# A change to a kernel

A Trainium2 kernel in raw Bass. Each change is traced through the code before it is run; then its result is given, and at the end why.

## The inputs

From the reference program:

~~~python
D_MODEL = 1024
BATCH = 1
SEQ = 2048
DEPTH = 1
DEC_BATCH = 1
DEC_SEQ = 64
PAST_LEN = 4096
CHUNK = 64
D_MIX = D_MODEL
ATTN_HEADS = 8
ATTN_KV_HEADS = 2
HEAD_DIM = 64
ATTN_GROUP = ATTN_HEADS // ATTN_KV_HEADS
ATTN_DIM = ATTN_HEADS * HEAD_DIM
KV_DIM = ATTN_KV_HEADS * HEAD_DIM
WINDOW = 128
GLA_HEADS = 4
GLA_DK = 32
GLA_DV = 64
GLA_KDIM = GLA_HEADS * GLA_DK
GLA_VDIM = GLA_HEADS * GLA_DV
GLA_LOWRANK = 16
GLA_TAU = 16.0
CONV_DIM = D_MIX - ATTN_DIM - GLA_VDIM
CONV_WIDTH = 31
NORM_EPS = 1e-6
NEG_INF = -1e30
IN_SPLITS = (ATTN_DIM, KV_DIM, KV_DIM, ATTN_DIM,
             GLA_KDIM, GLA_KDIM, GLA_VDIM, GLA_VDIM, GLA_LOWRANK,
             CONV_DIM, CONV_DIM, CONV_DIM)
IN_COLS = 2832
kernel_name = 'hybrid_streaming_encoder_step'
_drawn_inputs = setup_inputs
def setup_inputs(seed: int = 0) -> dict:
    key = jax.random.key(seed)
    ks = jax.random.split(key, 24)
    f32 = jnp.float32
    nrm = lambda k, shape, scale: jax.random.normal(k, shape, f32) * scale
    win_rows = min(WINDOW, PAST_LEN)
    return {
        'x_prompt': nrm(ks[0], (BATCH, SEQ, D_MODEL), 1.0),
        'x_sample': nrm(ks[1], (DEC_BATCH, DEC_SEQ, D_MODEL), 1.0),
        'cache_k': nrm(ks[2], (DEPTH, DEC_BATCH, win_rows, ATTN_KV_HEADS, HEAD_DIM), 1.0),
        'cache_v': nrm(ks[3], (DEPTH, DEC_BATCH, win_rows, ATTN_KV_HEADS, HEAD_DIM), 0.5),
        'state_gla': nrm(ks[4], (DEPTH, DEC_BATCH, GLA_HEADS, GLA_DK, GLA_DV), 0.5),
        'state_conv': nrm(ks[5], (DEPTH, DEC_BATCH, CONV_WIDTH - 1, CONV_DIM), 0.5),
        'norm_gain': 1.0 + nrm(ks[6], (DEPTH, D_MODEL), 0.05),
        'w_in': nrm(ks[7], (DEPTH, D_MODEL, IN_COLS), D_MODEL ** -0.5),
        'q_norm_gain': 1.0 + nrm(ks[8], (DEPTH, HEAD_DIM), 0.05),
        'k_norm_gain': 1.0 + nrm(ks[9], (DEPTH, HEAD_DIM), 0.05),
        'attn_sinks': nrm(ks[10], (DEPTH, ATTN_HEADS), 0.5),
        'gla_w_gate_up': nrm(ks[11], (DEPTH, GLA_LOWRANK, GLA_KDIM), GLA_LOWRANK ** -0.5),
        'gla_b_gate': nrm(ks[12], (DEPTH, GLA_KDIM), 0.1),
        'gla_norm_gain': 1.0 + nrm(ks[13], (DEPTH, GLA_DV), 0.05),
        'conv_w': nrm(ks[14], (DEPTH, CONV_WIDTH, CONV_DIM), CONV_WIDTH ** -0.5),
        'conv_b': nrm(ks[15], (DEPTH, CONV_DIM), 0.02),
        'conv_ln_gain': 1.0 + nrm(ks[16], (DEPTH, CONV_DIM), 0.05),
        'conv_ln_bias': nrm(ks[17], (DEPTH, CONV_DIM), 0.02),
        'conv_w_pw': nrm(ks[18], (DEPTH, CONV_DIM, CONV_DIM), CONV_DIM ** -0.5),
        'conv_b_pw': nrm(ks[19], (DEPTH, CONV_DIM), 0.02),
        'w_out': nrm(ks[20], (DEPTH, D_MIX, D_MODEL), D_MIX ** -0.5),
    }
def setup_inputs(seed=0):
    import zlib
    import numpy as np
    out = dict(_drawn_inputs(seed))
    spreads = {}
    factors = {'q_norm_gain': 23.857,
     'attn_sinks': 57.84,
     'gla_norm_gain': 3.987,
     'conv_b': 8.0,
     'conv_ln_gain': 5.26,
     'conv_ln_bias': 28.061,
     'conv_b_pw': 8.0}
    for name, (base, spread) in spreads.items():
        noise = np.random.default_rng([zlib.crc32(name.encode()), seed]).standard_normal(out[name].shape)
        drawn = base * np.exp(spread * noise) if base else spread * noise
        out[name] = __import__('jax').numpy.asarray(drawn.astype(out[name].dtype))
    for name, factor in factors.items():
        out[name] = (out[name] * factor).astype(out[name].dtype)
    return out
~~~

## The kernel

This version passes the check below. Parts that the changes do not touch are left out, as marked.

~~~python
from contextlib import ExitStack
import numpy as np
import concourse.bass as bass
from concourse import mybir
ALU = mybir.AluOpType
ACT = mybir.ActivationFunctionType
AX = mybir.AxisListType
F32 = mybir.dt.float32
F32R = mybir.dt.float32r
BF16 = mybir.dt.bfloat16
U16 = mybir.dt.uint16
U32 = mybir.dt.uint32
P = 128
D = 1024
KT = D // P
SEQ = 2048
DEC = 64
CHUNK = 64
TILES = SEQ // P + 1
LAST = TILES - 1
HEADS, KVH, HD = 8, 2, 64
GROUP = HEADS // KVH
GH, GK, GV, LR = 4, 32, 64, 16
CW = 31
HIST = CW - 1
CD = 256
CJ = CD // P
EPS = 1e-6
NEG = -1e30
ATT = HEADS * HD
AQ, AKV, AG = (0, 512), (512, 256), (768, 512)
GQK, GVC, GGC, GLR = (1280, 256), (1536, 256), (1792, 256), (2048, 16)
CV, CGL, CG = (2064, 256), (2320, 256), (2576, 256)
CHUNKS_A = [[AQ], [AKV], [AG]]
CHUNKS_B = [[GLR, GQK], [GVC, GGC], [CV, CGL], [CG]]
WIDTH_A = [sum(w for _, w in c) for c in CHUNKS_A]
WIDTH_B = [sum(w for _, w in c) for c in CHUNKS_B]
B_GLR, B_Q, B_K, B_V, B_GG, B_CV, B_CGL, B_CG = 0, 16, 144, 272, 528, 784, 1040, 1296
B_COLS = sum(WIDTH_B)
STAGES = 4
P_DVE, P_ACT = (0, 1, 2, 4, 6), (3, 5, 7)
INS = ["x_prompt", "x_sample", "cache_k", "cache_v", "state_gla", "state_conv", "norm_gain", "w_in",
       "q_norm_gain", "k_norm_gain", "attn_sinks", "gla_w_gate_up", "gla_b_gate", "gla_norm_gain",
       "conv_w", "conv_b", "conv_ln_gain", "conv_ln_bias", "conv_w_pw", "conv_b_pw", "w_out"]
OUTS = [(1, SEQ, D), (1, DEC, D), (1, 1, P, KVH, HD), (1, 1, P, KVH, HD), (1, 1, GH, GK, GV), (1, 1, HIST, CD),
        (1, 1, P, KVH, HD), (1, 1, P, KVH, HD), (1, 1, GH, GK, GV), (1, 1, HIST, CD)]
class Tile:
    def __init__(self, i, c):
        self.i, self.c = i, c
        self.par = c % 2
        self.n = 2 * i + c
        self.half = i + c // 2
        self.fixed = isinstance(self.n, int)
    def __add__(self, k):
        return Tile(self.i, self.c + k)
    def real(self):
        return not self.fixed or 0 <= self.n < TILES
def need(eng, sem, count):
    if isinstance(count, int) and count <= 0:
        return
    eng.wait_ge(sem, count)
def pieces_of(chunks, order):
    out = []
    widths = [sum(w for _, w in c) for c in chunks]
    for n in order:
        for k in range(KT):
            col = (k * widths[n],) if n == 3 else KT * sum(widths[:n]) + k * widths[n]
            out.append(("in", k, chunks[n], col, widths[n]))
    for k in range(4):
        for h in range(2):
            out.append(("out", k, h, W_OUT + k * D + h * 512, 512))
    return out
W_OUT = KT * sum(WIDTH_B[:3])
W_COLS = W_OUT + 4 * D
def build(nc, ins, consts, outs):
# ... lines 76 to 79 left out
    def sb(name, shape, dt=F32, ctx=es):
        return ctx.enter_context(nc.sbuf_tensor(name, shape, dt))
    def sem(name):
        return es.enter_context(nc.semaphore(name))
    with es:
        whi = sb("whi", [P, W_COLS], F32R)
        wlo = sb("wlo", [P, W_COLS], F32R)
        wraw = sb("wraw", [P, STAGES, 512])
        ident = sb("ident", [P, P])
        gain = sb("gain", [P, KT])
# ... lines 90 to 182 left out
        T = [es.enter_context(nc.psum_tensor(f"T{i}", [P, 512], F32)) for i in range(3)]
        J = [es.enter_context(nc.psum_tensor(f"J{i}", [P, 512], F32)) for i in range(3)]
        S = [es.enter_context(nc.psum_tensor(f"S{i}", [P, 512], F32)) for i in range(2)]
        f = lambda t: t.bitcast(F32)
        def weights(col, width):
            if isinstance(col, tuple):
                return w2hi[:, col[0]:col[0] + width], w2lo[:, col[0]:col[0] + width]
            return whi[:, col:col + width], wlo[:, col:col + width]
        class Pass:
            def __init__(self, tag, chunks, order):
                self.order = order
                self.pieces = pieces_of(chunks, order)
                self.widths = [sum(w for _, w in c) for c in chunks]
                self.raw = [sem(f"weights_loaded_{tag}{i}") for i in range(2 * STAGES if tag == "a" else STAGES)]
                self.whi = sem(f"weights_hi_{tag}")
                self.wlo = sem(f"weights_lo_{tag}")
                self.x_loaded = [sem(f"x_loaded_{tag}{i}") for i in range(2)]
                self.x_squared = sem(f"x_squared_{tag}")
                self.x_mean = sem(f"x_mean_{tag}")
                self.x_rinv = sem(f"x_rinv_{tag}")
                self.xn_ready = sem(f"xn_ready_{tag}")
                self.xT_psum = sem(f"xT_psum_{tag}")
                self.xT_hi = sem(f"xT_hi_{tag}")
                self.xT_lo = sem(f"xT_lo_{tag}")
                self.projected = [sem(f"projected_{tag}{i}") for i in range(len(chunks))]
                self.taken = [sem(f"projection_taken_{tag}{i}") for i in range(len(chunks))]
                self.res_loaded = [sem(f"res_loaded_{tag}{i}") for i in range(2)]
                self.y_hi = sem(f"y_hi_{tag}")
                self.y_lo = sem(f"y_lo_{tag}")
                self.out_psum = sem(f"out_psum_{tag}")
                self.out_added = sem(f"out_added_{tag}")
                self.out_stored = [sem(f"out_stored_{tag}{i}") for i in range(2)]
        A, B = Pass("a", CHUNKS_A, (0, 1, 2)), Pass("b", CHUNKS_B, (1, 2, 0, 3))
        first_consts = sem("first_consts")
        consts_a, consts_b, zeros_a, zeros_b = sem("consts_a"), sem("consts_b"), sem("zeros_a"), sem("zeros_b")
        zeros_b1, pool_consts = sem("zeros_b1"), sem("pool_consts")
        v_hi, v_lo = sem("v_hi"), sem("v_lo")
        qkT_psum, qkT_taken = sem("qkT_psum"), sem("qkT_taken")
        gate_psum, gate_tanh, gate_ready = sem("gate_psum"), sem("gate_tanh"), sem("gate_ready")
        s_psum, s_max, s_neg, s_exp = sem("scores_psum"), sem("scores_max"), sem("scores_neg"), sem("scores_exp")
        s_diff, s_esink, s_den, s_rden, p_ready = (sem("sink_diff"), sem("sink_exp"), sem("softmax_den"),
                                                  sem("softmax_rden"), [sem(f"p_ready{i}") for i in range(2)])
        n_step, n_mean, n_rinv, n_hi, n_lo = (sem("qk_norm_step"), sem("qk_mean"), sem("qk_rinv"), sem("qk_hi"),
                                              sem("qk_lo"))
        pt_psum, pt_hi, pt_lo = sem("pT_psum"), sem("pT_hi"), sem("pT_lo")
        o_psum, o_low, o_sum, y_gated = sem("o_psum"), sem("o_low"), sem("o_sum"), sem("y_gated")
        windows_stored = sem("windows_stored")
        c_hi, c_lo, c_psum, c_taken = sem("cache_hi"), sem("cache_lo"), sem("cache_psum"), sem("cache_taken")
        pass_a_done = sem("pass_a_done")
        states_stored, u_stored, dec_ready = sem("states_stored"), sem("u_stored"), sem("dec_ready")
        lr_taken, lr_psum, lr_T = sem("lowrank_taken"), sem("lowrank_psum"), sem("lowrank_T")
        z_psum, z_parts, z_exp, z_ln, la_ready = (sem("gate_logit_psum"), sem("gate_logit_parts"),
                                                 sem("gate_logit_exp"), sem("gate_logit_ln"), sem("log_decay_ready"))
        cum_psum, cum_exp, qk_scaled = sem("decay_sums_psum"), sem("decay_exp"), sem("gla_qk_scaled")
        g_psum, g_T, g_dec = sem("gla_T_psum"), sem("gla_T_taken"), sem("gla_decay")
        a_psum, a_masked, su_psum, go_psum = (sem("gla_scores_psum"), sem("gla_scores_masked"),
                                              sem("gla_state_psum"), sem("gla_o_psum"))
        g_state = sem("gla_state_ready")
        go_sq, go_ss, go_ms, go_r, go_n, go_g = (sem("gla_o_squared"), sem("gla_o_sums"), sem("gla_o_mean"),
                                                sem("gla_o_rinv"), sem("gla_o_normed"), sem("gla_y_ready"))
        th_ready, gates_ready, sg_ready, u_ready = (sem("tanh_ready"), sem("gates_ready"), sem("glu_gate_ready"),
                                                   sem("u_ready"))
        uT_psum, hist_ready, uT_taken, conv_step = (sem("uT_psum"), sem("hist_ready"), sem("uT_taken"),
                                                   sem("conv_step"))
        cT_psum, bn_step, ln_mean, ln_r, cn_ready = (sem("cT_psum"), sem("ln_step"), sem("ln_mean"), sem("ln_rinv"),
                                                    sem("conv_normed"))
        cnT_psum, cl_ready, cth_ready, cs_ready = (sem("cnT_psum"), sem("ln_affine_ready"), sem("conv_tanh"),
                                                  sem("conv_silu"))
        pw_psum, c2_ready, yc_ready, yT_psum = sem("pw_psum"), sem("pw_taken"), sem("conv_y_ready"), sem("yT_psum")
        N_CONSTS_A, N_CONSTS_B = 16 * 6, 16 * (14 + GH)
        B_16, B_17 = 2 * STAGES, 4 * STAGES
        def stage_of(ps, n):
            return n % (2 * STAGES) if ps is A and n < 3 * KT else n % STAGES
        def stage(i):
            return wraw[:, i, :] if i < STAGES else res[(i - STAGES) // 2][:, i % 2 * 512:(i % 2 + 1) * 512]
        def load_weights(eng, ps, first, last):
            for n, (part, k, what, col, width) in list(enumerate(ps.pieces))[first:last]:
                before = [m for m in range(n) if stage_of(ps, m) == stage_of(ps, n)]
                if before:
                    need(eng, ps.wlo, before[-1] + 1)
                rows = slice(k * P, (k + 1) * P)
                dst = stage(stage_of(ps, n))
                if part == "in":
                    at = 0
                    for first, w in what:
                        eng.dma_start(dst[:, at:at + w], io["w_in"][0, rows, first:first + w]).then_inc(
                            ps.raw[stage_of(ps, n)], 16)
                        at += w
                else:
                    r0 = (0 if ps is A else 512) + k * P
                    eng.dma_start(dst, io["w_out"][0, r0:r0 + P, what * 512:(what + 1) * 512]).then_inc(
                        ps.raw[stage_of(ps, n)], 16)
        def raw_counts(ps):
            count, out = [0] * (2 * STAGES), []
            for n, (part, k, what, col, width) in enumerate(ps.pieces):
                count[stage_of(ps, n)] += 16 * (len(what) if part == "in" else 1)
                out.append(count[stage_of(ps, n)])
            return out
        def split_hi(ps, a, b):
            for n, (part, k, what, col, width) in list(enumerate(ps.pieces))[a:b]:
                nc.scalar.wait_ge(ps.raw[stage_of(ps, n)], raw_counts(ps)[n])
                if ps is B and n == 0:
                    nc.scalar.wait_ge(A.projected[2], TILES)
                if ps is B and n == 3 * KT:
                    nc.scalar.wait_ge(windows_stored, 16 * 6)
                if ps is B and part == "out" and k == 0 and what == 0:
                    nc.scalar.wait_ge(A.out_psum, 2 * TILES)
                scale = gain[:, k:k + 1] if part == "in" else 1.0
                nc.scalar.activation(weights(col, width)[0], stage(stage_of(ps, n))[:, 0:width], ACT.Copy,
                                     scale=scale).then_inc(ps.whi, 1)
        def split_lo(ps, a, b):
            for n, (part, k, what, col, width) in list(enumerate(ps.pieces))[a:b]:
                nc.vector.wait_ge(ps.whi, n + 1)
                src = stage(stage_of(ps, n))[:, 0:width]
                hi, lo = weights(col, width)
                if part == "in":
                    nc.vector.scalar_tensor_tensor(lo, src, gain[:, k:k + 1], f(hi), ALU.mult,
                                                   ALU.subtract).then_inc(ps.wlo, 1)
                else:
                    nc.vector.tensor_tensor(lo, src, f(hi), ALU.subtract).then_inc(ps.wlo, 1)
        def x_rows(src_p, src_s, t, cols=slice(0, D)):
            if t.fixed and t.n == LAST:
                return src_s[0, 0:DEC, cols], DEC
            return src_p[0, bass.ds(t.n * P, P), cols], P
        def load_x(ps, t):
            need(nc.sync, ps.xn_ready, t.n - 1)
            src, rows = x_rows(io["x_prompt"], io["x_sample"], t)
            nc.sync.dma_start(xin[t.par][0:rows, :], src).then_inc(ps.x_loaded[t.par], 16)
        def load_res(ps, t):
            need(nc.sync, ps.out_stored[t.par], 32 * t.half)
            if ps is A and t.fixed and t.n == 0:
                nc.sync.wait_ge(ps.wlo, 3 * KT)
            if ps is A:
                src, rows = x_rows(io["x_prompt"], io["x_sample"], t)
            else:
                src, rows = x_rows(yp, ys, t)
            nc.sync.dma_start(res[t.par][0:rows, :], src).then_inc(ps.res_loaded[t.par], 16)
        def store_out(ps, t):
            for h in range(2):
                need(nc.sync, ps.out_added, 2 * t.n + h + 1)
                dst, rows = x_rows(yp, ys, t, slice(h * 512, (h + 1) * 512))
                nc.sync.dma_start(dst, res[t.par][0:rows, h * 512:(h + 1) * 512]).then_inc(
                    ps.out_stored[t.par], 16)
        def norm_square(ps, t):
            nc.scalar.wait_ge(ps.x_loaded[t.par], 16 * (t.half + 1))
            need(nc.scalar, ps.xT_psum, 2 * t.n)
            nc.scalar.activation(xn[:, :], xin[t.par][:, :], ACT.Square, accum_out=ssum[:, :]).then_inc(
                ps.x_squared, 1)
        def norm_rinv(ps, t):
            nc.gpsimd.wait_ge(ps.x_squared, t.n + 1)
            nc.gpsimd.tensor_tensor(msum[:, :], ssum[:, :], eps_d[:, :], ALU.add).then_inc(ps.x_mean, 1)
            nc.gpsimd.wait_ge(ps.x_mean, t.n + 1)
            nc.gpsimd.tensor_tensor(rinv[:, :], msum[:, :], mhalf[:, 0:1], ALU.pow).then_inc(ps.x_rinv, 1)
        def norm_scale(ps, t):
            nc.vector.wait_ge(ps.x_rinv, t.n + 1)
            nc.vector.tensor_scalar(xn[:, :], xin[t.par][:, :], rinv[:, :], D ** 0.5, ALU.mult,
                                    ALU.mult).then_inc(ps.xn_ready, 1)
        def x_bank(ps, t, g):
            early = ps is A or (t.fixed and t.n == 0)
            return T[1 - g if early else g]
        def transpose_x(ps, t, g):
            if g == 0:
                nc.tensor.wait_ge(ps.xn_ready, t.n + 1)
            for j in range(4):
                last = nc.tensor.transpose(x_bank(ps, t, g)[:, j * P:(j + 1) * P],
                                           xn[:, (4 * g + j) * P:(4 * g + j + 1) * P], ident[:, :])
            last.then_inc(ps.xT_psum, 1)
        def split_x_hi(ps, t, g):
            nc.scalar.wait_ge(ps.xT_psum, 2 * t.n + g + 1)
            nc.scalar.activation(xhi[:, 4 * g:4 * g + 4, :], x_bank(ps, t, g)[:, :].rearrange("p (j n) -> p j n", n=P),
                                 ACT.Copy).then_inc(ps.xT_hi, 1)
        def split_x_lo(ps, t, g):
            nc.vector.wait_ge(ps.xT_hi, 2 * t.n + g + 1)
            nc.vector.tensor_tensor(xlo[:, 4 * g:4 * g + 4, :],
                                    x_bank(ps, t, g)[:, :].rearrange("p (j n) -> p j n", n=P), f(xhi[:, 4 * g:4 * g + 4, :]), ALU.subtract).then_inc(ps.xT_lo, 1)
        def project(ps, t, c, bank, half=None):
# ... lines 359 to 372 left out
        def output(ps, t, h, bank):
            if h == 0:
                nc.tensor.wait_ge(ps.y_lo, (t.n + 1) * (2 if ps is A else 1))
            if t.fixed and t.n == 0:
                nc.tensor.wait_ge(ps.wlo, len(ps.pieces))
            for k in range(4):
                col = W_OUT + k * D + h * 512
                hi, lo = weights(col, 512)
                for n, (y, w) in enumerate(((yhi, hi), (yhi, lo), (ylo, hi))):
                    last = nc.tensor.matmul(bank[:, :], y[:, k, :], w, start=(k == 0 and n == 0),
                                            stop=(k == 3 and n == 2))
            last.then_inc(ps.out_psum, 1)
        def add_out(ps, t, h, bank):
            if h == 0:
                nc.vector.wait_ge(ps.res_loaded[t.par], 16 * (t.half + 1))
            nc.vector.wait_ge(ps.out_psum, 2 * t.n + h + 1)
            dst = res[t.par][:, h * 512:(h + 1) * 512]
            nc.vector.tensor_tensor(dst, bank[:, :], dst, ALU.add).then_inc(ps.out_added, 1)
        def over_tiles(eng, body, first=3, last=14):
            for c in range(-2, first):
                body(Tile(0, c))
            with eng.Fori(0, (last - first + 1) // 2) as i:
                body(Tile(i, first))
                body(Tile(i, first + 1))
            for c in range(last + 1, TILES + 1):
                body(Tile(0, c))
        def out_bank(t, h):
            return J[h + 1] if t.fixed and t.n == TILES else J[h]
        B0 = Tile(0, 0)
        def when(t, *steps):
            for s in steps if t.real() else ():
                s(t)
# ... lines 405 to 407 left out
        def _(sp):
# ... lines 409 to 424 left out
            def body_a(t):
# ... lines 426 to 433 left out
                if t.fixed and t.n == LAST - 1:
                    sp.wait_ge(A.xn_ready, TILES)
                    for i in range(2):
                        load_x(B, Tile(0, i))
                if t.fixed and t.n == 1:
# ... lines 439 to 452 left out
                    for h in range(GH):
                        sp.dma_start(sts[h * GK:(h + 1) * GK, h * GV:(h + 1) * GV], io["state_gla"][0, 0, h]).then_inc(
                            consts_b, 16)
                for at, first, last in ((LAST - 2, 0, STAGES), (LAST, STAGES, B_16 + STAGES),
                                        (TILES, B_16 + STAGES, B_17 + STAGES)):
                    if t.fixed and t.n == at:
                        load_weights(sp, B, first, last)
# ... lines 460 to 469 left out
            over_tiles(sp, body_a, 3, 12)
            load_weights(sp, B, B_17 + STAGES, 4 * KT)
            sp.wait_ge(pass_a_done, 4)
            sp.wait_ge(windows_stored, 16 * 6)
            load_weights(sp, B, 4 * KT, len(B.pieces))
            for i in range(2):
                sp.wait_ge(A.out_stored[i], 32 * ((TILES + 1 - i) // 2))
            def body_b(t):
                if t.fixed and t.n == -2:
                    return
                if (t + 3).real():
                    load_x(B, t + 3)
                if t.real():
                    load_res(B, t)
                if t.fixed and t.n in (LAST - 1, LAST):
                    end, dst = (P, pc_o) if t.n == LAST - 1 else (DEC, sc_o)
                    sp.wait_ge(u_ready, t.n + 1)
                    sp.dma_start(dst[0, 0], u[end - HIST:end, :]).then_inc(u_stored, 16)
                    st, dst = (stp, ps_o) if t.n == LAST - 1 else (sts, ss_o)
                    sp.wait_ge(g_state, t.n + 1)
                    for h in range(GH):
                        sp.dma_start(dst[0, 0, h], st[h * GK:(h + 1) * GK, h * GV:(h + 1) * GV]).then_inc(
                            states_stored, 16)
                if (t + -1).real():
                    store_out(B, t + -1)
            over_tiles(sp, body_b, 3, 12)
            for i in range(2):
                sp.wait_ge(B.out_stored[i], 32 * ((TILES + 1 - i) // 2))
            sp.wait_ge(states_stored, 16 * 8)
            sp.wait_ge(u_stored, 16 * 2)
# ... lines 500 to 506 left out
            def body_a(t):
                if not (t.fixed and t.n == -2):
                    when(t + 2, lambda n: norm_rinv(A, n))
                if t.fixed and t.n == LAST:
                    norm_rinv(B, B0)
                n = t + 1
                if n.real():
                    pool.wait_ge(n_step, 5 * n.n + 2)
                    nc.gpsimd.tensor_tensor(qms[:, :], qss[:, :], eps_h[:, 0:10], ALU.add).then_inc(
                        n_mean, 1)
                    pool.wait_ge(n_mean, n.n + 1)
                    nc.gpsimd.tensor_tensor(qr[:, :], qms[:, :], mhalf[:, 0:10], ALU.pow).then_inc(n_rinv, 1)
# ... lines 519 to 525 left out
            def body_b(t):
                p = t + -1
                if p.real():
                    pool.wait_ge(bn_step, 2 * p.n + 2)
                    nc.gpsimd.tensor_tensor(mve[:, :], mv[:, 1:2], eps_1[:, :], ALU.add).then_inc(ln_mean, 1)
                    pool.wait_ge(ln_mean, p.n + 1)
                    nc.gpsimd.tensor_tensor(rs[:, :], mve[:, :], mhalf[:, 0:1], ALU.pow).then_inc(ln_r, 1)
                if not (t.fixed and t.n == -2):
                    when(t + 2, lambda n: norm_rinv(B, n))
                if t.real():
                    pool.wait_ge(go_ss, t.n + 1)
                    nc.gpsimd.tensor_tensor(oms[:, :], oss[:, :], eps_h[:, 0:GH], ALU.add).then_inc(
                        go_ms, 1)
                    pool.wait_ge(go_ms, t.n + 1)
                    nc.gpsimd.tensor_tensor(orr[:, :], oms[:, :], mhalf[:, 0:GH], ALU.pow).then_inc(go_r, 1)
            over_tiles(pool, body_b)
        @block.scalar
        def _(act):
# ... lines 544 to 546 left out
            def body_a(t):
# ... lines 548 to 550 left out
                if t1.real():
                    split_x_hi(A, t1, 1)
                if t.fixed and t.n == TILES:
                    split_x_hi(B, B0, 1)
                if t.fixed and t.n == -1:
                    split_hi(A, KT, 3 * KT)
                if t.real():
                    def qk_taken(n):
                        act.wait_ge(qkT_psum, 3 * t.n + n + 1)
                        src = (T[2], T[1], T[0])[n][:, :].rearrange("p (a b) -> p a b", b=P)
                        if n < 2:
                            dst = qT[:, 4 * n:4 * n + 4, :]
                        else:
                            dst = kT[:, :, :, t.par * P:(t.par + 1) * P].rearrange("p h o n -> p (h o) n")
                        nc.scalar.activation(dst, src, ACT.Copy).then_inc(qkT_taken, 1)
# ... lines 566 to 576 left out
                if t.fixed and t.n == 0:
                    split_hi(A, 3 * KT, 3 * KT + STAGES)
                if t.fixed and t.n == LAST:
                    split_hi(B, 0, STAGES)
                if not (t.fixed and t.n == -2):
                    when(t + 2, lambda n: norm_square(A, n))
                if t.fixed and t.n == LAST:
                    nc.scalar.wait_ge(A.xT_psum, 2 * TILES)
                    norm_square(B, B0)
                if t1.real():
# ... lines 587 to 589 left out
                def exp_scores(n):
                    act.wait_ge(s_neg, 4 * t.n + n + 1)
                    for h in (2 * n, 2 * n + 1):
                        last = nc.scalar.activation(sc[:, h, :], sc[:, h, :], ACT.Exp, bias=nmx[:, h:h + 1],
                                                    accum_out=esum[:, h:h + 1])
                    last.then_inc(s_exp, 1)
                def pT_hi(k):
                    act.wait_ge(pt_psum, 4 * t.n + k + 1)
                    nc.scalar.activation(pthi[:, k % 2, :], T[k % 3][:, :], ACT.Copy).then_inc(pt_hi, 1)
                def o_low_half(g):
                    act.wait_ge(o_psum, 2 * t.n + g + 1)
                    need(act, o_sum, 4 * t.n + 2 * g)
                    nc.scalar.activation(olo[:, :], S[g][HD:P, :], ACT.Copy).then_inc(o_low, 1)
# ... lines 603 to 629 left out
                if t.fixed and t.n == LAST:
                    split_hi(B, STAGES, B_16)
                if t1.real():
                    act.wait_ge(A.projected[2], t1.n + 1)
# ... lines 634 to 644 left out
                if t.fixed and t.n == 0:
                    split_hi(A, 3 * KT + STAGES, len(A.pieces))
                if t.fixed and t.n == TILES:
                    split_hi(B, B_16, B_17)
            def y_hi_half(t, g):
                act.wait_ge(y_gated, 2 * t.n + g + 1)
                need(act, A.out_psum, 2 * t.n)
                nc.scalar.activation(yhi[:, 2 * g:2 * g + 2, :], osum[:, 2 * g:2 * g + 2, :],
                                     ACT.Copy).then_inc(A.y_hi, 1)
            def cache_hi(act):
                for o in range(2):
                    nc.scalar.activation(ckcat[:, :, o, o * HD:(o + 1) * HD],
                                         ckv[:, 0, :].rearrange("p (h d) -> p h d", d=HD), ACT.Copy).then_inc(c_hi, 1)
                nc.scalar.activation(vcat[1][:, :, 0:HD], ckv[:, 1, :].rearrange("p (h d) -> p h d", d=HD),
                                     ACT.Copy).then_inc(c_hi, 1)
                act.wait_ge(c_psum, 1)
                nc.scalar.activation(kT[:, :, :, P:2 * P].rearrange("p h o n -> p (h o) n"),
                                     T[0][:, :].rearrange("p (a b) -> p a b", b=P), ACT.Copy).then_inc(c_taken, 1)
# ... lines 663 to 665 left out
            def body_b(t):
# ... lines 667 to 671 left out
                if t.fixed and t.n == -1:
                    split_hi(B, B_17, 4 * KT)
                if t.real():
                    act.wait_ge(uT_psum, t.n + 1)
# ... lines 676 to 691 left out
                if t.real():
                    if t.fixed and t.n == 0:
                        split_hi(B, 4 * KT + STAGES, len(B.pieces))
                    act.wait_ge(cum_psum, t.n + 1)
                    nc.scalar.activation(ex[:, :, :], S[1][:, :].rearrange("p (a n) -> p a n", n=P),
# ... lines 697 to 722 left out
                if t1.real():
                    if t1.fixed and t1.n == 0:
                        split_hi(B, 4 * KT, 4 * KT + STAGES)
                    act.wait_ge(B.projected[3], t1.n + 1)
                    nc.scalar.activation(braw[t1.par][:, 1296:1552], J[0][:, 0:256], ACT.Copy).then_inc(B.taken[3], 1)
# ... lines 728 to 737 left out
                if t1.real():
                    act.wait_ge(lr_psum, t1.n + 1)
                    nc.scalar.activation(glrT[:, :], S[0][0:LR + 1, 0:P], ACT.Copy).then_inc(lr_T, 1)
            over_tiles(act, body_b)
        @block.vector
        def _(dve):
            for i in range(1):
                nc.vector.memset(f(vcat[1][:, :, :]), 0.0).then_inc(zeros_a, 1)
                nc.vector.memset(f(kT[:, :, :, P:2 * P]), 0.0).then_inc(zeros_a, 1)
                nc.vector.memset(sc[:, :, P:2 * P], NEG).then_inc(zeros_a, 1)
            dve.wait_ge(first_consts, 32)
            norm_scale(A, Tile(0, 0))
            split_lo(A, 0, KT)
            heads = lambda b: b.rearrange("p (h d) -> p h d", d=HD)
            def y_lo_half(t, g):
                dve.wait_ge(A.y_hi, 2 * t.n + g + 1)
                nc.vector.tensor_tensor(ylo[:, 2 * g:2 * g + 2, :], osum[:, 2 * g:2 * g + 2, :],
                                        f(yhi[:, 2 * g:2 * g + 2, :]), ALU.subtract).then_inc(A.y_lo, 1)
            def body_a(t):
                t1, t2 = t + 1, t + 2
                def scores_max(n):
                    for e in range(2):
                        h = 2 * n + e
                        cols = slice(0, P) if t.fixed and t.n == 0 else slice(0, 2 * P)
                        b0 = 0 if t.par else P
                        nc.vector.tensor_tensor_reduce(
                            out=sc[:, h, cols], in0=S[n % 2][:, e * 256:(e + 1) * 256][:, cols],
                            in1=bias[:, h, b0:b0 + 256][:, cols], scale=1.0, scalar=sinks[:, h:h + 1],
                            op0=ALU.add, op1=ALU.max, accum_out=mx[:, h:h + 1]).then_inc(s_max, 1)
                def scores_neg(n):
                    nc.vector.tensor_scalar(nmx[:, 2 * n:2 * n + 2], mx[:, 2 * n:2 * n + 2], -1.0, None,
                                            ALU.mult).then_inc(s_neg, 1)
                if t.fixed and t.n == LAST:
                    dve.wait_ge(c_hi, 3)
                    for o in range(2):
                        nc.vector.tensor_tensor(ckcat[:, :, o, (1 - o) * HD:(2 - o) * HD],
                                                ckv[:, 0, :].rearrange("p (h d) -> p h d", d=HD),
                                                f(ckcat[:, :, o, o * HD:(o + 1) * HD]), ALU.subtract).then_inc(c_lo, 1)
                    nc.vector.tensor_tensor(vcat[1][:, :, HD:P], ckv[:, 1, :].rearrange("p (h d) -> p h d", d=HD),
                                            f(vcat[1][:, :, 0:HD]), ALU.subtract).then_inc(c_lo, 1)
                if t1.real():
                    split_x_lo(A, t1, 1)
                if t.fixed and t.n == TILES:
                    split_x_lo(B, B0, 1)
                if t.fixed and t.n == -1:
                    split_lo(A, KT, 3 * KT)
                    dve.wait_ge(consts_a, N_CONSTS_A)
                if t.real():
                    dve.wait_ge(v_hi, t.n + 1)
                    nc.vector.tensor_tensor(vcat[t.par][:, :, HD:P], heads(raw[:, 640:768]),
                                            f(vcat[t.par][:, :, 0:HD]), ALU.subtract).then_inc(v_lo, 1)
                if (t + -1).real():
                    y_lo_half(t + -1, 1)
                if t.fixed and t.n == 0:
                    split_lo(A, 3 * KT, 3 * KT + STAGES)
                if t.fixed and t.n == LAST:
                    split_lo(B, 0, STAGES)
                if t.fixed and t.n == TILES:
                    split_lo(B, B_16, B_16 + STAGES)
                if t.real():
                    need(dve, pt_psum, 4 * t.n)
                    dve.wait_ge(s_psum, 4 * t.n + 1)
                    dve.wait_ge(gate_tanh, t.n + 1)
                    nc.vector.scalar_tensor_tensor(gth[:, :], gth[:, :], 1.0, T[2][:, :], ALU.add,
                                                   ALU.mult).then_inc(gate_ready, 1)
                    scores_max(0)
                    dve.wait_ge(s_max, 8 * t.n + 2)
                    dve.wait_ge(s_psum, 4 * t.n + 2)
                    scores_neg(0)
                    scores_max(1)
                    dve.wait_ge(s_max, 8 * t.n + 4)
                    scores_neg(1)
                if not (t.fixed and t.n == -2) and t2.real():
                    dve.wait_ge(A.x_rinv, t2.n + 1)
                    need(dve, s_psum, 4 * t.n + 3)
                    norm_scale(A, t2)
                if t.fixed and t.n == LAST:
                    norm_scale(B, B0)
                if t.real():
                    if not t2.real():
                        dve.wait_ge(s_psum, 4 * t.n + 3)
                    scores_max(2)
                    dve.wait_ge(s_max, 8 * t.n + 6)
                    dve.wait_ge(s_psum, 4 * t.n + 4)
                    scores_neg(2)
                    scores_max(3)
                    dve.wait_ge(s_max, 8 * t.n + 8)
                    scores_neg(3)
                    dve.wait_ge(s_neg, 4 * t.n + 4)
                    nc.vector.tensor_tensor(sdif[:, :], sinks[:, :], nmx[:, :], ALU.add).then_inc(s_diff, 1)
                if t1.real():
                    dve.wait_ge(A.taken[1], t1.n + 1)
                    if t1.fixed and t1.n == LAST:
                        dve.wait_ge(windows_stored, 16 * 4)
                    nc.vector.tensor_tensor(qkn[:, :], raw[:, 0:640], raw[:, 0:640], ALU.mult).then_inc(n_step, 1)
                    dve.wait_ge(n_step, 5 * t1.n + 1)
                    nc.vector.tensor_reduce(qss[:, :], qkn[:, :].rearrange("p (h d) -> p h d", d=HD), AX.X,
                                            ALU.add).then_inc(n_step, 1)
                if t.real():
                    dve.wait_ge(s_exp, 4 * t.n + 4)
                    dve.wait_ge(s_esink, t.n + 1)
                    nc.vector.tensor_tensor(den[:, :], esum[:, :], esink[:, :], ALU.add).then_inc(s_den, 1)
                    dve.wait_ge(s_den, t.n + 1)
                    nc.vector.reciprocal(rden[:, :], den[:, :]).then_inc(s_rden, 1)
                    dve.wait_ge(s_rden, t.n + 1)
                    for h in P_DVE:
                        nc.vector.tensor_scalar(sc[:, h, :], sc[:, h, :], rden[:, h:h + 1], None,
                                                ALU.mult).then_inc(p_ready[0], 1)
                if t.fixed and t.n == LAST:
                    split_lo(B, STAGES, B_16)
                def pT_lo(k):
                    dve.wait_ge(pt_hi, 4 * t.n + k + 1)
                    nc.vector.tensor_tensor(ptlo[:, k % 2, :], T[k % 3][:, :], f(pthi[:, k % 2, :]),
                                            ALU.subtract).then_inc(pt_lo, 1)
                def y_half(g):
                    dve.wait_ge(o_low, 2 * t.n + g + 1)
                    for e in range(2):
                        pick = lambda b: b.rearrange("p (j e n) -> p j e n", e=2, n=P)[:, :, e, :]
                        nc.vector.tensor_tensor(osum[e * HD:(e + 1) * HD, 2 * g:2 * g + 2, :],
                                                pick(S[g][0:HD, :]), pick(olo[:, :]), ALU.add).then_inc(o_sum, 1)
                    dve.wait_ge(o_sum, 4 * t.n + 2 * g + 2)
                    nc.vector.scalar_tensor_tensor(osum[:, 2 * g:2 * g + 2, :], osum[:, 2 * g:2 * g + 2, :], 0.5,
                                                   gth[:, 256 * g:256 * g + 256].rearrange("p (j n) -> p j n", n=P),
                                                   ALU.mult, ALU.mult).then_inc(y_gated, 1)
                if t.real():
                    pT_lo(0)
                    pT_lo(1)
                if t1.real():
                    dve.wait_ge(n_rinv, t1.n + 1)
                    nc.vector.tensor_tensor(heads(qkn[:, :]), heads(raw[:, 0:640]),
                                            qr[:, :].unsqueeze(2).to_broadcast([P, 10, HD]),
                                            ALU.mult).then_inc(n_step, 1)
                    dve.wait_ge(n_step, 5 * t1.n + 3)
                    nc.vector.scalar_tensor_tensor(heads(qkn[:, 0:512]), heads(qkn[:, 0:512]), 1.0,
                                                   qkgain[:, 0, :].unsqueeze(1).to_broadcast([P, HEADS, HD]),
                                                   ALU.mult, ALU.mult).then_inc(n_step, 1)
                    nc.vector.scalar_tensor_tensor(heads(qkn[:, 512:640]), heads(qkn[:, 512:640]), HD ** 0.5,
                                                   qkgain[:, 1, :].unsqueeze(1).to_broadcast([P, KVH, HD]),
                                                   ALU.mult, ALU.mult).then_inc(n_step, 1)
                if (t + -1).real():
                    add_out(A, t + -1, 0, out_bank(t, 0))
                if t1.real():
                    dve.wait_ge(n_hi, 3 * t1.n + 3)
                    nc.vector.tensor_tensor(qcat[:, :, HD:P], heads(qkn[:, 0:512]), f(qcat[:, :, 0:HD]),
                                            ALU.subtract).then_inc(n_lo, 1)
                    for o in range(2):
                        nc.vector.tensor_tensor(kcat[:, :, o, (1 - o) * HD:(2 - o) * HD], heads(qkn[:, 512:640]),
                                                f(kcat[:, :, o, o * HD:(o + 1) * HD]), ALU.subtract).then_inc(n_lo, 1)
                if t.real():
                    y_half(0)
                    pT_lo(2)
                    pT_lo(3)
                when(t + 2, lambda n: split_x_lo(A, n, 0))
                if t.fixed and t.n == LAST:
                    split_x_lo(B, B0, 0)
                if t.fixed and t.n == TILES:
                    split_lo(B, B_16 + STAGES, B_17)
                if (t + -1).real():
                    add_out(A, t + -1, 1, out_bank(t, 1))
                if t.real():
                    y_lo_half(t, 0)
                    y_half(1)
                if t.fixed and t.n == 0:
                    split_lo(A, 3 * KT + STAGES, len(A.pieces))
            over_tiles(dve, body_a)
            dve.sem_inc(pass_a_done, 1)
            dve.wait_ge(pass_a_done, 4)
            def body_b(t):
                t1, p = t + 1, t + -1
                r = braw[t.par]
                st = sts if t.fixed and t.n == LAST else stp
                if t.fixed and t.n == -1:
                    split_lo(B, B_17, 4 * KT)
                if t.fixed and t.n == 0:
                    dve.wait_ge(consts_b, N_CONSTS_B)
                    dve.wait_ge(zeros_b, 4)
                if t.real():
                    dve.wait_ge(z_psum, t.n + 1)
                    nc.vector.tensor_scalar(zm[:, :], S[0][:, 0:P], 0.0, None, ALU.min).then_inc(z_parts, 1)
                    dve.wait_ge(z_parts, 2 * t.n + 1)
                    nc.vector.scalar_tensor_tensor(az[:, :], zm[:, :], 2.0, S[0][:, 0:P], ALU.mult,
                                                   ALU.subtract).then_inc(z_parts, 1)
                def ln_stats(p):
                    dve.wait_ge(cT_psum, p.n + 1)
                    nc.vector.bn_stats(bst[:, :], S[0][:, 256:512]).then_inc(bn_step, 1)
                    dve.wait_ge(bn_step, 2 * p.n + 1)
                def ln_scale(p):
                    dve.wait_ge(ln_r, p.n + 1)
                    nc.vector.tensor_scalar(cn[:, :], S[0][:, 256:512], mv[:, 0:1], rs[:, :], ALU.subtract,
                                            ALU.mult).then_inc(cn_ready, 1)
                if p.real() and t.real():
                    ln_stats(p)
                if t.real():
                    if t.fixed and t.n == LAST:
                        nc.vector.tensor_copy(ub[t.par][:, :, 0:HIST], uh[:, :, :]).then_inc(hist_ready, 1)
                    elif t.fixed and t.n == 0:
                        nc.vector.memset(ub[t.par][:, :, 0:HIST], 0.0).then_inc(hist_ready, 1)
                    else:
                        nc.vector.tensor_copy(ub[t.par][:, :, 0:HIST], ub[1 - t.par][:, :, P:P + HIST]).then_inc(
                            hist_ready, 1)
                if p.real() and t.real():
                    nc.vector.bn_aggr(mv[:, :], bst[:, :]).then_inc(bn_step, 1)
                if t.real():
                    dve.wait_ge(uT_taken, t.n + 1)
                    dve.wait_ge(hist_ready, t.n + 1)
                    conv(t, 0, 6)
                    dve.wait_ge(z_ln, t.n + 1)
                    nc.vector.tensor_tensor(zm[:, :], zm[:, :], ez[:, :], ALU.subtract).then_inc(la_ready, 1)
                if p.real() and t.real():
                    ln_scale(p)
                if t.real():
                    conv(t, 6, 20)
# ... lines 950 to 962 left out
                if t.fixed and t.n == -1:
                    split_lo(B, 4 * KT, 4 * KT + STAGES)
                if t.fixed and t.n == 0:
                    split_lo(B, 4 * KT + STAGES, len(B.pieces))
                if p.real():
                    dve.wait_ge(cth_ready, p.n + 1)
# ... lines 969 to 1056 left out
        def _(pe):
            pe.wait_ge(first_consts, 32)
            def body_a(t):
# ... lines 1060 to 1062 left out
                if t1.real():
                    need(pe, pt_lo, 4 * t.n)
                    transpose_x(A, t1, 1)
                if t.fixed and t.n == TILES:
                    pe.wait_ge(pt_lo, 4 * TILES)
                    transpose_x(B, B0, 1)
                    pe.wait_ge(A.out_added, 2 * LAST - 1)
                    project(B, B0, 1, J[0])
                if t.real():
# ... lines 1072 to 1087 left out
                if t1.real():
                    need(pe, A.out_added, 2 * t.n - 2)
                    project(A, t1, 0, J[0], 0)
                if t.real():
# ... lines 1092 to 1104 left out
                def scores(n):
                    if n < 2:
                        need(pe, o_sum, 4 * t.n)
                    else:
                        pe.wait_ge(s_max, 8 * t.n + 2 * (n - 1))
                    for e in range(2):
                        h = 2 * n + e
                        for o in range(2):
                            last = nc.tensor.matmul(S[n % 2][:, e * 256:(e + 1) * 256], qT[:, h, :],
                                                    kT[:, h // GROUP, o, :], start=(o == 0), stop=(o == 1))
                    last.then_inc(s_psum, 1)
# ... lines 1116 to 1119 left out
                if t1.real():
                    need(pe, A.out_added, 2 * t.n - 2)
                    project(A, t1, 1, J[1])
                if t.real():
                    scores(2)
                    scores(3)
                if t1.real():
                    need(pe, A.taken[2], t1.n)
                    project(A, t1, 2, J[2])
                def pT(g, n):
                    bank = T[(2 * g + n) % 3]
                    k = 2 * g + n
                    if k == 2:
                        pe.wait_ge(gate_ready, t.n + 1)
                    if k == 3:
                        pe.wait_ge(pt_lo, 4 * t.n + 1)
                    for j in range(GROUP):
                        h = GROUP * g + j
                        e = 1 if h in P_ACT else 0
                        mine = (P_DVE, P_ACT)[e]
                        pe.wait_ge(p_ready[e], len(mine) * t.n + mine.index(h) + 1)
                        last = nc.tensor.transpose(bank[:, j * P:(j + 1) * P],
                                                   sc[:, GROUP * g + j, n * P:(n + 1) * P], ident[:, :])
                    last.then_inc(pt_psum, 1)
                def pv(g):
                    pe.wait_ge(pt_lo, 4 * t.n + 2 * g + 2)
                    if g == 0:
                        pe.wait_ge(v_lo, t.n + 1)
                    for n in range(2):
                        for m, pt in enumerate((pthi, ptlo)):
                            last = nc.tensor.matmul(S[g][:, :], vcat[n][:, g, :], pt[:, n, :],
                                                    start=(n == 0 and m == 0), stop=(n == 1 and m == 1))
                    last.then_inc(o_psum, 1)
                def out(h):
                    if (t + -1).real():
                        if t1.real():
                            pe.wait_ge(A.taken[h], t1.n + 1)
                        elif h == 0 and not t1.real():
                            need(pe, A.out_added, 2 * t.n - 2)
                        output(A, t + -1, h, out_bank(t, h))
                if t.real():
                    pT(0, 0)
                    pT(0, 1)
                out(0)
                if t.real():
                    pv(0)
                    pT(1, 0)
                    pT(1, 1)
                when(t + 2, lambda n: transpose_x(A, n, 0))
                if t.fixed and t.n == LAST:
                    transpose_x(B, B0, 0)
                out(1)
                if t.real():
                    pv(1)
            over_tiles(pe, body_a)
            pe.sem_inc(pass_a_done, 1)
            pe.wait_ge(pass_a_done, 4)
            def body_b(t):
                t1, p = t + 1, t + -1
                r = braw[t.par]
                st = sts if t.fixed and t.n == LAST else stp
                if t.fixed and t.n == 0:
                    pe.wait_ge(consts_b, N_CONSTS_B)
                    pe.wait_ge(zeros_b, 4)
                def conv_T(p):
                    pe.wait_ge(conv_step, 2 * CW * (p.n + 1))
                    pe.wait_ge(a_masked, 2 * (p.n + 1))
                    for j in range(CJ):
                        last = nc.tensor.transpose(S[0][:, (2 + j) * P:(3 + j) * P], acc[:, j, :], ident[:, :])
                    last.then_inc(cT_psum, 1)
                if p.real() and t.real():
                    pe.wait_ge(lr_T, t.n + 1)
                    conv_T(p)
                if t.real():
                    pe.wait_ge(lr_T, t.n + 1)
                    nc.tensor.matmul(S[0][:, 0:P], glrT[:, :], wup[:, :], start=True, stop=True).then_inc(z_psum, 1)
                    pe.wait_ge(u_ready, t.n + 1)
                    need(pe, go_n, 2 * t.n)
                    for j in range(CJ):
                        last = nc.tensor.transpose(T[2][:, j * P:(j + 1) * P], u[:, j * P:(j + 1) * P], ident[:, :])
                    last.then_inc(uT_psum, 1)
                if t1.real():
                    need(pe, B.taken[3], t1.n)
                    if not (t1.fixed and t1.n == 0):
                        project(B, t1, 1, J[0])
                if t.real():
                    pe.wait_ge(la_ready, t.n + 1)
                    need(pe, g_state, t.n)
                    for n in range(4):
                        rows = slice(0, DEC) if n == 2 and t.fixed and t.n == LAST else slice(0, P)
                        last = nc.tensor.matmul(S[1][:, n * P:(n + 1) * P], tri[rows, n, :], zm[rows, :], start=True,
                                                stop=True)
                    last.then_inc(cum_psum, 1)
                if p.real():
                    pe.wait_ge(cn_ready, p.n + 1)
                    for j in range(CJ):
                        last = nc.tensor.transpose(T[1][:, (2 + j) * P:(3 + j) * P], cn[:, j * P:(j + 1) * P],
                                                   ident[:, :])
                    last.then_inc(cnT_psum, 1)
                if t1.real():
                    need(pe, B.out_added, 2 * p.n - 1)
                    project(B, t1, 2, J[1])
                if t.real():
                    pe.wait_ge(qk_scaled, 6 * t.n + 6)
                    pe.wait_ge(uT_taken, t.n + 1)
                    if t1.real():
                        pe.wait_ge(B.xT_lo, 2 * t1.n + 2)
                    nc.tensor.transpose(T[0][:, 0:P], qt[:, :], ident[:, :])
                    nc.tensor.transpose(T[0][:, P:2 * P], qf[:, :], ident[:, :])
                    nc.tensor.transpose(T[0][:, 2 * P:3 * P], kk[:, :], ident[:, :])
                    nc.tensor.transpose(T[0][:, 3 * P:3 * P + 64], kt0[:, :], ident[0:64, 0:64]).then_inc(g_psum, 1)
                    if p.real():
                        pe.wait_ge(cl_ready, 2 * p.n + 2)
                    nc.tensor.transpose(T[1][:, 0:P], ex[:, 1, :], ident[:, :]).then_inc(g_dec, 1)
                if t1.real():
                    need(pe, B.out_added, 2 * p.n)
                    project(B, t1, 0, J[2])
                if p.real():
# ... lines 1238 to 1278 left out
                def out(h):
                    if p.real():
                        if t1.real():
                            pe.wait_ge(B.taken[2 - 2 * h], t1.n + 1)
                        else:
                            need(pe, B.out_added, 2 * p.n - 1 + h)
                        output(B, p, h, J[1 + h])
                out(0)
# ... lines 1287 to 1317 left out
def kernel(**inputs):
# ... lines 1319 to 1322 left out
    for name in INS:
        a = np.ascontiguousarray(inputs[name])
        arrays[f"in_{name}"] = a
        ins.append(nc.dram_tensor(f"in_{name}", a.shape, mybir.dt.from_np(a.dtype), kind="ExternalInput").ap())
    for n, a in enumerate(shape_constants()):
        a = np.ascontiguousarray(a)
        arrays[f"const_{n}"] = a
        consts.append(nc.dram_tensor(f"const_{n}", a.shape, mybir.dt.from_np(a.dtype), kind="ExternalInput").ap())
    outs = [nc.dram_tensor(f"out_{n}", shape, F32, kind="ExternalOutput").ap() for n, shape in enumerate(OUTS)]
# ... lines 1332 to 1335 left out
~~~

## The check

Each version is built for the chip and then run in the instruction-level simulator with its race detector on. The run must end, and the outputs must be finite and agree with the reference within bounds. A version can fail by a data race, a semaphore race, a deadlock, NaN or inf, wrong values, a read of memory that it has not written, or a refusal by the build. The simulator fills memory that was never written with NaN and refuses most reads of bytes that still belong to an earlier tile.

## Change 1, to the kernel above

~~~diff
--- before.py
+++ after.py
@@ -250,7 +250,7 @@
                                                   sem("conv_silu"))
         pw_psum, c2_ready, yc_ready, yT_psum = sem("pw_psum"), sem("pw_taken"), sem("conv_y_ready"), sem("yT_psum")
         N_CONSTS_A, N_CONSTS_B = 16 * 6, 16 * (14 + GH)
-        B_16, B_17 = 2 * STAGES, 4 * STAGES
+        B_16, B_17 = 2 * STAGES, 5 * STAGES
         def stage_of(ps, n):
             return n % (2 * STAGES) if ps is A and n < 3 * KT else n % STAGES
         def stage(i):
@@ -790,10 +790,8 @@
                     y_lo_half(t + -1, 1)
                 if t.fixed and t.n == 0:
                     split_lo(A, 3 * KT, 3 * KT + STAGES)
-                if t.fixed and t.n == LAST:
-                    split_lo(B, 0, STAGES)
                 if t.fixed and t.n == TILES:
-                    split_lo(B, B_16, B_16 + STAGES)
+                    split_lo(B, B_16, B_16 + 2 * STAGES)
                 if t.real():
                     need(dve, pt_psum, 4 * t.n)
                     dve.wait_ge(s_psum, 4 * t.n + 1)
@@ -825,6 +823,8 @@
                     scores_neg(3)
                     dve.wait_ge(s_neg, 4 * t.n + 4)
                     nc.vector.tensor_tensor(sdif[:, :], sinks[:, :], nmx[:, :], ALU.add).then_inc(s_diff, 1)
+                if t.fixed and t.n == LAST:
+                    split_lo(B, 0, STAGES)
                 if t1.real():
                     dve.wait_ge(A.taken[1], t1.n + 1)
                     if t1.fixed and t1.n == LAST:
@@ -891,7 +891,7 @@
                 if t.fixed and t.n == LAST:
                     split_x_lo(B, B0, 0)
                 if t.fixed and t.n == TILES:
-                    split_lo(B, B_16 + STAGES, B_17)
+                    split_lo(B, B_16 + 2 * STAGES, B_17)
                 if (t + -1).real():
                     add_out(A, t + -1, 1, out_bank(t, 1))
                 if t.real():
~~~

### Trace

1. The hunks.
 - `B_17` goes from 16 to 20. It bounds SP loads, ScalarE `split_hi` and VectorE `split_lo` over pass B pieces, and touches `wraw`, `whi`, `wlo` and the semaphores `B.raw`, `B.whi`, `B.wlo`.
 - VectorE at t = LAST: `split_lo(B, 0, STAGES)` is removed before the scores. At t = TILES the early split becomes 8..16 instead of 8..12.
 - VectorE at LAST: the same `split_lo(B, 0, STAGES)` is placed after `sdif`.
 - VectorE at TILES: the later split becomes 16..20 instead of 12..16.

2. Does every piece get split once, in order? There are 40 B pieces: chunk 1 is 0..7, chunk 2 is 8..15, chunk 0 is 16..23, chunk 3 is 24..31 and out is 32..39. ScalarE order: 0..4, 4..8 at LAST, `split_hi(B, B_16, B_17)` = 8..20 at TILES, `split_hi(B, B_17, 4 * KT)` = 20..32 in body_b, then 32..36 and 36..40. VectorE order: 0..4, 4..8, 8..16, 16..20, 20..32, 32..36, 36..40. The ranges meet without gap or overlap, so `ps.wlo` count n + 1 still means piece n.

3. SP ranges: 0..4 at LAST-2, 4..12 at LAST, 12..24 at TILES, 24..32 after the loop, then 32..40. Piece n uses stage n % 4 and waits `need(eng, ps.wlo, before[-1] + 1)`, that is wlo ≥ n-3. Piece 20 waits for 17, piece 23 for 20. VectorE reaches 20 within body_a at TILES, so SP leaves the block. Each stage's raw semaphore has only one piece in flight, since its reuse waits for the split of the previous piece; both DMAs of a two-part piece are covered by the full count. That closes the concern over two DMAs sharing one semaphore.

4. Can the moved `split_lo(B, 0, 4)` close a cycle at LAST? ScalarE runs `split_hi(B, 0, STAGES)` before `norm_square(B, B0)` and before `exp_scores`; it needs raw 0..3, loaded at LAST-2, and `A.projected[2]` ≥ 17, issued by TensorE at t = LAST-1. VectorE now passes the scores, whose `s_psum` and `s_max` waits involve TensorE, and `norm_scale(B, B0)`, which waits `x_rinv` through GpSimd from that ScalarE square. None needs B.wlo. SP holds at piece 4 (wlo ≥ 1) longer. Its x loads for B were issued at LAST-1, before that hold.

5. Does ScalarE wait for data behind SP's longer hold? Its `split_hi(B, 4, 8)` needs raw 4..7, released by wlo 1..4. The exp work needs `s_neg`, and all four `scores_neg` precede the moved split. `s_den` and the probabilities follow it, but the split needs only whi 4, which ScalarE already gave. VectorE's own 4..8 comes after the probabilities as before. SP was already held until then by pieces 8..11 (wlo 5..8), so no SP work beyond the loads was available earlier in the old code. No cycle closes here.

6. At TILES, VectorE waits for whi 9..16 before `add_out(A, LAST, 0)`. ScalarE's 8..20 comes at the end of its body; pieces 12..15 need SP with wlo 9..12, produced by this VectorE run piece by piece. Then 16..19 need wlo 13..16, also done there. `y_lo_half(LAST, 1)` precedes the split, so TensorE's `output` is not starved; its B projection 1 needs chunk 1, complete since LAST. The store of LAST needs `add_out(..., 1)`, after the 16..20 split. SP lines 426-433 and 460-469 are left out; a store of LAST before the loads would already have blocked the old 12..16 split, which also preceded that add.

7. Do pieces 16..19 overwrite live weights? They fill columns 0..1087 of `whi`/`wlo`. Pass A's projections all ended before `A.projected[2]` reached 17, waited at piece 0; the Trainium skill states that matmuls complete in program order. A's output weights start at 10368 and B chunk 1 at 2176. VectorE inherits the order through `ps.whi`. No overlap.

8. Does the removed early split carry an ordering into LAST's scores? `sc` is guarded by `need(dve, pt_psum, 4 * t.n)`, the S banks by `s_psum`, and `xn` by `B.x_rinv`, whose chain includes `A.xT_psum` ≥ 34. Middle tiles such as t = 8 run the same scores without any split, so it carried nothing for them.

9. Body_b: piece 24 waits wlo 21, from VectorE's 20..32 at t = -1 after `pass_a_done`. SP does not gate that semaphore in the printed increments. ScalarE's windows wait at n = 24 still falls in body_b. `project` is partly left out, so its exact wlo wait is unseen; wlo only advances earlier than before there.

10. No fault was found. The riskiest access is the reload of stages 0..3 with pieces 20..23 during TILES, closed by `need(eng, ps.wlo, before[-1] + 1)`. The forecast is a pass, with a small residue for a cycle through SP or ScalarE lines left out.

Verdict before the run: it passes the check (chance of passing: 93 in 100).

### Result

The version failed with a data race.

~~~text
PsumBankConflict: PSUM bank conflict (core 0): PE WRITE(J1) and the earlier DVE READ(J1) both use PSUM bank 4, partitions 0-31, and nothing orders them: the earlier instruction is DVE instruction #991 and engine PE is only synchronized with DVE instructions through #990.
Prior Instruction I-2704 : DVE TensorTensor wait:S[out_psum_a]>=33 out=[dt.float32@res0_set:[[1024, 128], [1, 512]]] in=[dt.float32@J1_set:[[512, 128], [1, 512]], dt.float32@res0_set:[[1024, 128], [1, 512]]] op=AluOpType.add  update:S[out_added_a]++1
Current Instruction I-5941 :  PE Matmult wait:S[weights_lo_b]>=16 out=[dt.float32@J1_set:[[512, 128], [1, 512]]] in=[dt.float32r@whi_set+6272:[[14464, 128], [1, 512]], dt.float32r@xhi_set:[[1024, 128], [1, 128]]] start_tensor_calc=True stop_tensor_calc=False tile_size=(128, 128) tile_position=(0, 0) 
~~~

## Trying a fix

The message sets PE's first matmul of `project(B, t1, 2, J[1])` in `body_b` at t = -1 (column 6272 = 8 * (272 + 512), chunk 2) against DVE #991, which waits `out_psum_a` >= 33: `add_out(A, LAST, 0, ...)`, reading J[1] by `out_bank`. PE waits `weights_lo_b` >= 16. Formerly DVE produced 13..16 after that add, so 16 implied it. `split_lo(B, B_16, B_16 + 2 * STAGES)` now produces 16 before it, so PE knows only #990. `pass_a_done` comes from a bare `sem_inc`, which gives no completion, and `need(pe, B.out_added, ...)` is empty here. A repair can supply `A.out_added` >= 2 * 16 + 0 + 1 = 33 before this projection; waiting there keeps the moved splits. J[2] likely stays covered: chunk 0 needs count 24, whose pieces 20..23 follow the second add.

~~~diff
--- before.py
+++ after.py
@@ -1219,4 +1219,6 @@
                 if t1.real():
                     need(pe, B.out_added, 2 * p.n - 1)
+                    if t1.fixed and t1.n == 0:
+                        pe.wait_ge(A.out_added, 2 * TILES - 1)
                     project(B, t1, 2, J[1])
                 if t.real():
~~~

Count 33 is raised by DVE #991 itself, so the wait orders its J1 read before the matmul. The later increment to 34 follows 33 on DVE and is harmless. No cycle is expected: PE has already issued the output that this add needs, and DVE reaches the add through splits that need only ScalarE and SP in pass A. The remaining risk is another access that leaned on the old place of a split, or a left-out line. Chance of passing: 90 in 100.

The patched version passed the check.

The run confirms that waiting for 33 before this projection removes the reported conflict, with the moved splits kept; the patched version was not run on a chip. The patch cures the fault, and its order is no more than the read of J1 needs. `project(B, t1, 0, J[2])` has no such wait: its cover by count 24 is a guess at the left-out lines of `project`, and `pe.wait_ge(A.out_added, 2 * TILES)` there would make it explicit.

## Why change 1 failed

The deciding rule is in the message and in the Trainium skill's PSUM page: TensorE and VectorE on one bank and quadrant are not arbitrated, so an order must be supplied, and an increment by the sequencer alone is no completion signal. Before the change the count of pass B's low weights supplied that order by its place in VectorE's program, with no wait that named the bank. A chip could suffer the collision; that was not run.

The trace in hindsight. Step 9 went wrong: "wlo only advances earlier than before there". It treated an earlier count as harmless, though a wait on wlo also covers whatever VectorE had issued before that increment. No step listed the PSUM banks that VectorE reads between the old and new positions of pieces 12..15. Step 6 named `add_out(A, LAST, 0)` but tested only for a cycle. Step 9 also took `pass_a_done` only as a gate that might hang, without asking whether `sem_inc` shows completion.

The printed code showed the reuse: `out_bank` gives J1 at TILES, and `project(B, t1, 2, J[1])` writes it with a guard that vanishes at p.n = -2. Step 10 therefore ranked a `wraw` reload as riskiest when J1 was. Steps 2 and 3, on the order of the pieces and their counts, hold on recount.

To carry over. When a semaphore-incrementing instruction moves ahead of another access on the same engine, check whether a waiter on that count touches the same PSUM bank, or the same SBUF bytes, and relied on the old order, above all where its own guard is zero or negative on the first trip.
